# A change to a kernel

A Trainium2 kernel in Tile for eight cores. Each change is traced through the code before it is run; then its result is given, and at the end why.

## The inputs

From the reference program:

~~~python
D_MODEL = 1024
BATCH = 1
SEQ = 2048
DEPTH = 1
GRID_W = 64
CTX_LEN = 256
ROPE_THETA = 10000.0
Q_BLOCK = 128
EPS = 1e-6
MLA_HEADS = 6
MLA_NOPE = 64
MLA_ROPE = 32
MLA_V = 64
MLA_Q_RANK = 256
MLA_KV_RANK = 128
GQA_HEADS = 6
GQA_KV_HEADS = 2
GQA_HEAD_DIM = 64
CONV_WIDTH = 256
D_FF = 4 * D_MODEL
MLA_OUT = MLA_HEADS * MLA_V
GQA_OUT = GQA_HEADS * GQA_HEAD_DIM
MIX_WIDTH = MLA_OUT + GQA_OUT + CONV_WIDTH
GQA_KV_W = GQA_KV_HEADS * GQA_HEAD_DIM
KV_COLS = MLA_KV_RANK + MLA_ROPE + 2 * GQA_KV_W
Q_COLS = MLA_Q_RANK + GQA_HEADS * GQA_HEAD_DIM
IN_COLS = KV_COLS + Q_COLS + 3 * CONV_WIDTH
ALPHA = (2.0 * DEPTH) ** 0.25
BETA = (8.0 * DEPTH) ** -0.25
N_MOD = 6
kernel_name = "hybrid_mla_gqa_shortconv_dit_trunk"
_drawn_inputs = setup_float32
def setup_float32(seed: int = 0) -> dict:
    key = jax.random.key(0)
    ks = jax.random.split(key, 24)
    nrm = jax.random.normal
    f32 = jnp.float32
    d = D_MODEL
    return {
        "x": nrm(ks[0], (BATCH, SEQ, d), f32),
        "c": nrm(ks[1], (BATCH, d), f32),
        "ctx": nrm(ks[2], (BATCH, CTX_LEN, d), f32),
        "c_ctx": nrm(ks[3], (d,), f32),
        "w_ada": nrm(ks[4], (DEPTH, d, N_MOD * d), f32) * (0.5 * d ** -0.5),
        "b_ada": nrm(ks[5], (DEPTH, N_MOD * d), f32) * 0.01,
        "w_in": nrm(ks[6], (DEPTH, d, IN_COLS), f32) * d ** -0.5,
        "g_cq": 1.0 + 0.1 * nrm(ks[7], (DEPTH, MLA_Q_RANK), f32),
        "w_uq": nrm(ks[8], (DEPTH, MLA_Q_RANK, MLA_HEADS * (MLA_NOPE + MLA_ROPE)), f32) * MLA_Q_RANK ** -0.5,
        "g_ckv": 1.0 + 0.1 * nrm(ks[9], (DEPTH, MLA_KV_RANK), f32),
        "w_ukv": nrm(ks[10], (DEPTH, MLA_KV_RANK, MLA_HEADS * (MLA_NOPE + MLA_V)), f32) * MLA_KV_RANK ** -0.5,
        "g_qn": 1.0 + 0.1 * nrm(ks[11], (DEPTH, GQA_HEAD_DIM), f32),
        "g_kn": 1.0 + 0.1 * nrm(ks[12], (DEPTH, GQA_HEAD_DIM), f32),
        "w_conv": nrm(ks[13], (DEPTH, 3, CONV_WIDTH), f32) * 3.0 ** -0.5,
        "w_o": nrm(ks[14], (DEPTH, MIX_WIDTH, d), f32) * (BETA * MIX_WIDTH ** -0.5),
        "ln1_g": 1.0 + 0.1 * nrm(ks[15], (DEPTH, d), f32),
        "ln1_b": 0.02 * nrm(ks[16], (DEPTH, d), f32),
        "w_mlp1": nrm(ks[17], (DEPTH, d, D_FF), f32) * d ** -0.5,
        "w_mlp2": nrm(ks[18], (DEPTH, D_FF, d), f32) * (BETA * D_FF ** -0.5),
        "ln2_g": 1.0 + 0.1 * nrm(ks[19], (DEPTH, d), f32),
        "ln2_b": 0.02 * nrm(ks[20], (DEPTH, d), f32),
    }
def setup_float32(seed=0):
    import zlib
    import numpy as np
    out = dict(_drawn_inputs(seed))
    spreads = {}
    factors = {'ctx': 8.0,
     'c_ctx': 8.0,
     'b_ada': 6.302,
     'g_cq': 8.0,
     'w_uq': 7.373,
     'g_ckv': 8.0,
     'g_qn': 8.0,
     'g_kn': 8.0,
     'ln1_b': 2.875,
     'ln2_b': 2.957}
    for name, (base, spread) in spreads.items():
        noise = np.random.default_rng([zlib.crc32(name.encode()), seed]).standard_normal(out[name].shape)
        drawn = base * np.exp(spread * noise) if base else spread * noise
        out[name] = __import__('jax').numpy.asarray(drawn.astype(out[name].dtype))
    for name, factor in factors.items():
        out[name] = (out[name] * factor).astype(out[name].dtype)
    return out
def setup_inputs():
    return {k: jnp.asarray(v).astype(jnp.bfloat16) for k, v in setup_float32(0).items()}
~~~

## The kernel

This version passes the check below. Parts that the changes do not touch are left out, as marked.

~~~python
import numpy as np
import concourse.bass as bass
import concourse.tile as tile
from concourse import mybir
from concourse.libnrt import PhysicalAddress, get_dma_mask_from_physical, logical_to_physical_core_id
BF = mybir.dt.bfloat16
FH = mybir.dt.float16
F32 = mybir.dt.float32
ACT = mybir.ActivationFunctionType
ALU = mybir.AluOpType
AX = mybir.AxisListType
ALPHA = 2.0 ** 0.25
EPS = 1e-6
ET = mybir.EngineType
S = 2048
RG = [list(range(8))]
def input_shard_spec():
    ax = ("core_a", "core_b", "hbm")
    return {
        "x": (None, ax, None),
        "ctx": (None, ax, None),
        "c": (None, ax),
        "c_ctx": (ax,),
        "w_ada": (None, ax, None),
    }
def _tables():
    pos = np.arange(S)
    row, col = pos // 64, pos % 64
    def cs(dim):
        nf = dim // 4
        inv = 10000.0 ** (-np.arange(nf, dtype=np.float64) / nf)
        ang = np.concatenate([row[:, None] * inv, col[:, None] * inv], axis=-1)
        cos = np.repeat(np.cos(ang), 2, axis=1).T
        sin = np.repeat(np.sin(ang), 2, axis=1).T.copy()
        sin[0::2] *= -1.0
        return cos, sin
    c64, s64 = cs(64)
    c32, s32 = cs(32)
    g = np.stack([np.tile(c64, (2, 1)), np.tile(s64, (2, 1))], axis=1)
    m = np.stack([np.tile(c32, (4, 1)), np.tile(s32, (4, 1))], axis=1)
    return g.astype(np.float16), m.astype(np.float16)
def kernel(tc: tile.TileContext, ins: dict, outs: list) -> None:
# ... lines 43 to 55 left out
    pid = nc.sync.partition_id()
    pidv = nc.gpsimd.partition_id()
    from contextlib import ExitStack
    with ExitStack() as es:
        cp = es.enter_context(tc.sbuf_pool(name="const", bufs=1))
        big = es.enter_context(tc.sbuf_pool(name="big", bufs=1))
        wk = es.enter_context(tc.sbuf_pool(name="wk", bufs=2))
        ps = es.enter_context(tc.psum_pool(name="ps", bufs=1))
        def S1(shape, dt=F32, name="s1"):
            return ps.tile(shape, dt, tag="s1", bufs=2, name=name)
        def S2(shape, dt=F32, name="s2"):
            return ps.tile(shape, dt, tag="s2", bufs=3, name=name)
        def PV(shape, dt=F32, name="pv"):
            return ps.tile(shape, dt, tag="pv", bufs=1, name=name)
        M1 = cp.tile([128, 8, 32], F32, name="M1")
        M2 = cp.tile([128, 8, 32], F32, name="M2")
        KG = big.tile([128, 2, 2304], FH, tag="KG", name="KG")
        KT2 = [big.tile([128, 3, 2304], FH, tag=f"B{i + 1}", name=f"KT{i}") for i in range(2)]
        VG = big.tile([128, 8, 2, 130], FH, tag="VG", name="VG")
        VM = big.tile([128, 8, 2, 390], FH, tag="C", name="VM")
        VCGr = big.tile([32, 8, 130], FH, tag="VCGr", name="VCGr")
        VCMr = big.tile([32, 8, 390], FH, tag="VCMr", name="VCMr")
        HB = cp.tile([128, 10, 4], FH, name="HB")
        man = ExitStack()
        man.enter_context(tc.manual_schedule(engines={ET.PE, ET.Activation, ET.DVE, ET.Pool, ET.SP}))
        ccr = cp.tile([128, 2], BF, name="ccr")
        wada = big.tile([128, 6144], BF, tag="wada", name="wada")
        cstt = cp.tile([128, 3, 128], FH, name="cstt")
        ident = cstt[:, 0, :]
        swp = cstt[:, 1, :]
        xin = big.tile([128, 2, 1024], BF, tag="xin", name="xin")
        zin = big.tile([32, 1024], BF, tag="KTs", name="zin")
        winA = big.tile([128, 8, 1056], BF, tag="A1", name="winA")
        winB = big.tile([128, 8, 768], BF, tag="A2", name="winB")
        winv = ins["w_in"][0].rearrange("(j p) c -> p j c", p=128)
        prA = cp.tile([48, 128], BF, name="prA")
        prC = cp.tile([5, 128], BF, name="prC")
        prB = cp.tile([22, 128], BF, name="prB")
        rg = cp.tile([128, 2, 256], FH, name="rg")
        rm = cp.tile([128, 2, 256], FH, name="rm")
        wukv = cp.tile([128, 768], BF, name="wukv")
        wuq = cp.tile([128, 2, 576], BF, name="wuq")
        nc.scalar.dma_start(ccr[:, 1:2], ins["c_ctx"][:].unsqueeze(1))
        nc.scalar.preload_act_table_set("natural_log_exp_and_others")
        nc.scalar.dma_start(cstt[:], cst_d[:, :, :])
        nc.scalar.dma_start(zin[:], ins["ctx"][0])
        nc.sync.dma_start(ccr[:, 0:1], ins["c"][0, :].unsqueeze(1))
        nc.sync.dma_start(wada[:, 0:2048], ins["w_ada"][0][:, 0:2048])
        nc.sync.dma_start(xin[:], ins["x"][0].rearrange("(t p) d -> p t d", p=128))
        nc.sync.dma_start(prA[:], ins["b_ada"][0].rearrange("(r c) -> r c", c=128))
        nc.sync.dma_start(prC[0:1, :], ins["g_ckv"][:, :])
        nc.sync.dma_start(prC[1:2, 0:64], ins["g_kn"][:, :])
        nc.sync.dma_start(prC[1:2, 64:128], ins["g_kn"][:, :])
        nc.sync.dma_start(prC[2:3, 0:64], ins["g_qn"][:, :])
        w1v = ins["w_mlp1"][0].rearrange("(j p) c -> p j c", p=128)
        w2v = ins["w_mlp2"][0].rearrange("(j p) c -> p j c", p=128)
        warm = cp.tile([128, 512], BF, name="warm")
        nc.vector.memset(warm[:], 1.0)
        epsc = cp.tile([128, 2], F32, name="epsc")
        nc.vector.memset(epsc[:, 0:1], EPS)
        nc.vector.memset(epsc[:, 1:2], EPS / ALPHA ** 2)
        onesf = cp.tile([128, 128], BF, name="onesf")
        nc.vector.memset(onesf[:], 1.0)
        bonesf = cp.tile([128, 128], BF, name="bonesf")
# ... lines 120 to 124 left out
        CC = ccs.enter_context(tc.collective(
            replica_groups=RG,
            shared_outs=[M1[:], M2[:], KG[0:64], KT2[0][0:96], KT2[1][0:96], VG[:], VM[:], VCGr[:], VCMr[:], HB[:]], sems=8))
        def send(k, dst, src, pat):
            return CC.remote_dma_broadcast_einops(dst, src, remote_sem=CC.sems[k], repeat=pat)
        def heat(n):
            w = PV([128, 512], name="wm")
            for _ in range(n):
                nc.tensor.matmul(w[:], lhsT=warm[:, 0:128], rhs=warm[:], start=True, stop=True)
        sc = cp.tile([128, 2], F32, name="sc")
        nc.scalar.activation(sc[:], ccr[:], ACT.Exp, scale=-1.0)
        nc.vector.tensor_scalar(sc[:], sc[:], 1.0, None, op0=ALU.add)
        nc.vector.reciprocal(sc[:], sc[:])
        sh = cp.tile([128, 2], FH, name="sh")
        nc.vector.tensor_tensor(sh[:], sc[:], ccr[:], op=ALU.mult)
        heat(5)
        adp = PV([128, 16, 2], name="adp")
        for t in range(16):
            nc.tensor.matmul(adp[:, t, :], lhsT=wada[:, t * 128:(t + 1) * 128], rhs=sh[:], start=True, stop=True)
        heat(3)
        ads = cp.tile([128, 32], F32, name="ads")
        nc.vector.tensor_copy(ads[:], adp[:].rearrange("p t c -> p (t c)"))
        n = send(0, M1[:], ads[:], "R p f -> S p R f")
        CC.wait_inc(CC.sems[0], n, acquire=[M1[:]])
        nc.vector.memset(winA[0:1, 0, 128:130], 0.0)
        nc.sync.dma_start(winA[:, :, 128:416], winv[:, :, 128:416])
        nc.sync.dma_start(prC[2:3, 64:128], ins["g_qn"][:, :])
        nc.sync.dma_start(prC[3:5, :], ins["g_cq"][0].rearrange("(r c) -> r c", c=128))
        nc.sync.dma_start(rg[:], gtab_d[:, :, bass.ds(pid * 256, 256)])
        nc.sync.dma_start(winA[:, :, 672:1056], winv[:, :, 672:1056])
        nc.sync.dma_start(winA[:, :, 0:128], winv[:, :, 0:128])
# ... lines 156 to 159 left out
        identb = cp.tile([128, 128], BF, name="identb")
        nc.vector.tensor_copy(identb[:], ident)
        PAD16 = 33632256.0
        KTs = big.tile([96, 6, 288], FH, tag="KTs2", name="KTs")
        KGs = big.tile([64, 2, 288], FH, tag="KGs", name="KGs")
        VGs = big.tile([128, 2, 2, 65], FH, tag="VGs", name="VGs")
        VMs = big.tile([128, 2, 6, 65], FH, tag="VMs", name="VMs")
        VCGs = big.tile([32, 2, 65], FH, tag="VCGs", name="VCGs")
        VCMs = big.tile([32, 6, 65], FH, tag="VCMs", name="VCMs")
        QT = big.tile([128, 6, 256], FH, tag="QT", name="QT")
        QG = big.tile([128, 6, 256], FH, tag="QG", name="QG")
        AM = [cp.tile([128, 2, 128], FH, name=f"AM{i}") for i in range(2)]
# ... lines 172 to 179 left out
        def pad(e, K, r0):
            e.memset(K[r0:128].rearrange("p h c -> p (h c)").bitcast(F32), PAD16)
# ... lines 182 to 197 left out
        pT = cp.tile([128, 48], F32, name="pT")
        nc.vector.tensor_copy(pT[:], pps[:, 0:48])
        bT = pT[:, 0:48]
        nc.vector.tensor_scalar(pT[:, 8:16], pT[:, 8:16], 1.0, None, op0=ALU.add)
        heat(7)
        ppc = PV([128, 64], BF, name="ppc")
        nc.tensor.transpose(ppc[:, 0:5], prC[:], identb[0:5, 0:5])
        pC = cp.tile([128, 5], F32, name="pC")
        gqs = cp.tile([128, 3], F32, name="gqs")
        Mx = cp.tile([128, 16, 2], F32, name="Mx")
        nc.vector.tensor_reduce(Mx[:].rearrange("p t c -> p (t c)"), M1[:].rearrange("p r f -> p f r"), AX.X, ALU.add)
        nc.vector.tensor_tensor(Mx[:], Mx[:], bT[:, 0:16].unsqueeze(2).to_broadcast([128, 16, 2]), op=ALU.add)
        uT = big.tile([128, 8, 288], FH, tag="uT", name="uT")
        ct = wk.tile([128, 8, 32], F32, tag="t1", name="ct")
        JO = [0, 4, 1, 5, 2, 6, 3, 7]
        for j in JO:
            tp = tps[j // 4]
            jj = j % 4
            if j < 4:
                nc.vector.tensor_scalar(uT[:, j, 0:256], tp[:, jj, :], Mx[:, 8 + j, 0:1], Mx[:, j, 0:1], op0=ALU.mult, op1=ALU.add)
            else:
                nc.scalar.activation(uT[:, j, 0:256], tp[:, jj, :], ACT.Identity, scale=Mx[:, 8 + j, 0:1], bias=Mx[:, j, 0:1])
            if j == 0:
                nc.vector.tensor_tensor(ct[:], tpc[:], Mx[:, 8:16, 1:2].to_broadcast([128, 8, 32]), op=ALU.mult)
                nc.vector.tensor_tensor(uT[:, :, 256:288], ct[:], Mx[:, 0:8, 1:2].to_broadcast([128, 8, 32]), op=ALU.add)
        def proj(ps_ap, c0, n, rows=288):
            for k, j in enumerate(JO):
                l = winA[:, j, c0:c0 + n] if c0 < 1056 else winB[:, j, c0 - 1056:c0 - 1056 + n]
                nc.tensor.matmul(ps_ap, lhsT=l, rhs=uT[:, j, 0:rows], start=(k == 0), stop=(k == 7))
        def square(pp, rows):
            sq = wk.tile([128, rows], BF, tag="sq", bufs=3, name="sq")
            nc.scalar.activation(sq[:], pp, ACT.Square)
            return sq
        def stat(sqs, onesm, rows, mk):
            st = mk([128, rows], name="st")
            for i, sq in enumerate(sqs):
                nc.tensor.matmul(st[:], lhsT=onesm, rhs=sq[:], start=(i == 0), stop=(i == len(sqs) - 1))
            return st
        def rstd(st, n, rows):
            r = wk.tile([128, rows], F32, tag="rstd", bufs=3, name="rstd")
            nc.scalar.activation(r[:], st[:], ACT.Ln, scale=1.0 / n, bias=epsc[:, 0:1])
            nc.scalar.activation(r[:], r[:], ACT.Exp, scale=-0.5)
            return r
# ... lines 241 to 247 left out
        def vgt(t):
            nn = 128 if t < 2 else 32
            for j in range(8):
                nc.tensor.matmul(vg[0:nn, t, :], lhsT=uT[:, j, t * 128:t * 128 + nn], rhs=winA[:, j, 288:416], start=(j == 0), stop=(j == 7))
        def sendK(k, K, Ks):
            n1 = send(k, K[:, :, 0:2048].rearrange("p h (r c) -> p h r c", r=8), Ks[:, :, 0:256], "R p h f -> S p h R f")
            n2 = send(k, K[:, :, 2048:2304].rearrange("p h (r c) -> p h r c", r=8), Ks[:, :, 256:288], "R p h f -> S p h R f")
            CC.wait_inc(CC.sems[k], n1 + n2, acquire=[K])
        def sendV(k, V, Vs, VCr, VCs):
            n1 = send(k, V[:].rearrange("p r t c -> p r (t c)"), Vs[:].rearrange("p t h c -> p (t h c)"), "R p f -> S p R f")
            n2 = send(k, VCr[:], VCs[:].rearrange("p h c -> p (h c)"), "R p f -> S p R f")
            CC.wait_inc(CC.sems[k], n1 + n2, acquire=[V[:], VCr[:]])
        VCG = big.tile([128, 2, 130], FH, tag="VCG", name="VCG")
        VCM = big.tile([128, 2, 390], FH, tag="VCM", name="VCM")
# ... lines 262 to 265 left out
        def gq_proj(jj):
            if jj == 2:
                gqp[2] = S2([128, 256], name="gq2")[:]
            proj(gqp[jj], 672 + jj * 128, 128, rows=256)
            sqq.append(square(gqp[jj], 256))
        gqn = [None] * 3
        rq_ = [None] * 3
        def gq_fin(jj, st):
            rq_[jj] = rstd(st, 64, 256)
        def gq_nrm(jj):
            gqn[jj] = wk.tile([128, 256], FH, tag="gqn", bufs=2, name="gqn")
            nc.vector.scalar_tensor_tensor(gqn[jj][:], gqp[jj], gqs[:, 0:1], rq_[jj][:], op0=ALU.mult, op1=ALU.mult)
        def gq_rope(jj):
            rq = S2([128, 256], name="rq")
            nc.tensor.matmul(rq[:], lhsT=swp, rhs=gqn[jj][:], start=True, stop=True)
            t1 = wk.tile([128, 256], F32, tag="t1", name="t1")
            t2 = wk.tile([128, 256], F32, tag="t2", name="t2")
            nc.gpsimd.tensor_tensor(t1[:], gqn[jj][:], rg[:, 0, :], op=ALU.mult)
            nc.vector.tensor_tensor(t2[:], rq[:], rg[:, 1, :], op=ALU.mult)
            for i in range(2):
                q = slice(i * 64, i * 64 + 64)
                nc.vector.tensor_tensor(QG[0:64, jj * 2 + i, :], t1[q], t2[q], op=ALU.add)
# ... lines 288 to 290 left out
        gkn = wk.tile([128, 288], FH, tag="gkn", bufs=1, name="gkn")
        nc.vector.scalar_tensor_tensor(gkn[:], gk[:], pC[:, 1:2], r_g[:], op0=ALU.mult, op1=ALU.mult)
        vgt(0)
        st0 = stat([sqq[0]], bonesf[:], 256, S2)
        rot = PV([128, 256], name="rot")
        nc.tensor.matmul(rot[:], lhsT=swp, rhs=gkn[:, 0:256], start=True, stop=True)
        t1 = wk.tile([128, 256], F32, tag="t1", name="t1")
        t2 = wk.tile([128, 256], F32, tag="t2", name="t2")
# ... lines 299 to 312 left out
        vgt(2)
        st1 = stat([sqq[1]], bonesf[:], 256, PV)
        nc.scalar.copy(VCGs[:, :, 0:64], vg[0:32, 2, :].rearrange("p (h c) -> p h c", h=2))
        gq_fin(1, st1)
        nc.scalar.copy(VGs[:, :, :, 0:64], vg[:, 0:2, :].rearrange("p t (h c) -> p t h c", h=2))
        gq_rope(0)
# ... lines 319 to 321 left out
        nc.sync.dma_start(wada[:, 2048:6144], ins["w_ada"][0][:, 2048:6144])
        nc.sync.dma_start(prB[0:6, :], ins["w_conv"][0].rearrange("w (r c) -> (w r) c", c=128))
        nc.sync.dma_start(prB[6:14, :], ins["ln1_g"][0].rearrange("(r c) -> r c", c=128))
        nc.sync.dma_start(prB[14:22, :], ins["ln1_b"][0].rearrange("(r c) -> r c", c=128))
        gq_nrm(1)
        gq_proj(2)
        gq_rope(1)
        st2 = stat([sqq[2]], bonesf[:], 256, PV)
        gq_fin(2, st2)
        ck = S2([128, 288], name="ck")
        proj(ck[:], 0, 128)
        sqc = square(ck[:], 288)
        ckn = big.tile([128, 288], FH, tag="ckn", name="ckn")
        nc.scalar.copy(ckn[:], ck[:])
        pk = wk.tile([128, 288], FH, tag="pk", bufs=1, name="pk")
        kps = wk.tile([96, 288], FH, tag="kps", bufs=1, name="kps")
        kpr = wk.tile([96, 288], FH, tag="kpr", bufs=1, name="kpr")
        wuv = wukv[:].rearrange("p (h c) -> p h c", c=128)[:, :, 64:128]
        cqn = big.tile([128, 2, 256], FH, tag="cqn", name="cqn")
        X = {}
        def m_stat():
            stc = stat([sqc], onesf[:], 288, PV)
            X["rc"] = rstd(stc, 128, 288)
        def m_kp():
            kp = S2([128, 288], name="kp")
            for jj in range(2):
                for a in range(4):
                    nc.tensor.matmul(kp[32 * a:32 * a + 32, :], lhsT=winA[:, 2 * a + jj, 128:160], rhs=uT[:, 2 * a + jj, 0:288], start=(jj == 0), stop=(jj == 1))
            nc.scalar.copy(pk[:], kp[:])
        def m_ckn():
            nc.vector.scalar_tensor_tensor(ckn[:], ckn[:], pC[:, 0:1], X["rc"][:], op0=ALU.mult, op1=ALU.mult)
        def m_kpr():
            rot2 = PV([128, 256], name="rot2")
            kp2 = S2([128, 288], name="kp2")
            nc.tensor.matmul(kp2[64:96, :], lhsT=cstt[:, 2, 0:32], rhs=pk[:], start=True, stop=True)
            nc.tensor.matmul(rot2[64:96, :], lhsT=cstt[:, 2, 32:64], rhs=pk[:, 0:256], start=True, stop=True)
            nc.scalar.copy(kps[64:96], kp2[64:96, :])
            u1 = wk.tile([96, 256], F32, tag="t1", name="u1")
            u2 = wk.tile([96, 256], F32, tag="t2", name="u2")
            nc.gpsimd.tensor_tensor(u1[64:96], kps[64:96, 0:256], rm[64:96, 0, :], op=ALU.mult)
            nc.vector.tensor_tensor(u2[64:96], rot2[64:96, :], rm[64:96, 1, :], op=ALU.mult)
            nc.vector.tensor_tensor(kpr[64:96, 0:256], u1[64:96], u2[64:96], op=ALU.add)
            nc.scalar.copy(kpr[64:96, 256:288], kps[64:96, 256:288])
        def m_kn(h):
            kn = S2([128, 288], name="kn")
            for a in range(2):
                c = (h + a) * 128
                nc.tensor.matmul(kn[64 * a:64 * a + 64, :], lhsT=wukv[:, c:c + 64], rhs=ckn[:], start=True, stop=True)
            for a in range(2):
                nc.scalar.copy(KTs[0:64, h + a, :], kn[64 * a:64 * a + 64, :])
        def m_pe(i):
            nc.scalar.copy(KTs[64:96, 3 * i:3 * i + 3, :], kpr[64:96, :].unsqueeze(1).to_broadcast([32, 3, 288]))
            sendK(3 + 2 * i, KT2[i][0:96], KTs[:, 3 * i:3 * i + 3, :])
        def m_vp(t):
            nn = 128 if t < 2 else 32
            vp = S2([128, 6, 64], name="vp")
            nc.tensor.matmul(vp[0:nn], lhsT=ckn[:, t * 128:t * 128 + nn], rhs=wuv, start=True, stop=True)
            nc.scalar.copy(VMs[:, t, :, 0:64] if t < 2 else VCMs[:, :, 0:64], vp[0:nn])
        def m_v():
            sendV(4, VM, VMs, VCMr, VCMs)
            for i in range(4):
                nc.sync.dma_start(VCM[32 * i:32 * i + 32, :, :], VCMr[:].rearrange("p (t i) c -> p t i c", i=4)[:, :, i, :])
        def q_cq(i):
            cqp[i] = S2([128, 256], name="cq")[:]
            proj(cqp[i], 416 + i * 128, 128, rows=256)
            X["sq%d" % i] = square(cqp[i], 256)
            nc.scalar.copy(cqn[:, i, :], cqp[i])
        def q_stat():
            stq = stat([X["sq0"], X["sq1"]], onesf[:], 256, PV)
            X["rq"] = rstd(stq, 256, 256)
        def q_cqn():
            for i in range(2):
                nc.vector.scalar_tensor_tensor(cqn[:, i, :], cqn[:, i, :], gqs[:, 1 + i:2 + i], X["rq"][:], op0=ALU.mult, op1=ALU.mult)
        mixT = big.tile([128, 8, 256], FH, tag="mixT", name="mixT")
        prx = big.tile([128, 2, 258], FH, name="prx")
        pr = prx[:, :, 1:257]
        cbs = big.tile([128, 2, 256], FH, name="cbs")
        chs = [None, None]
        def conv_a(j):
            a = S2([128, 256], name="cva")
            proj(a[:], 1056 + j * 128, 128, rows=256)
            chs[j] = wk.tile([128, 256], FH, tag="sq", bufs=3, name="chs")
            nc.scalar.copy(chs[j][:], a[:])
        def conv_b(j):
            a = S2([128, 256], name="cvc")
            proj(a[:], 1568 + j * 128, 128, rows=256)
            nc.scalar.copy(pr[:, j, :], a[:])
            nc.gpsimd.tensor_tensor(pr[:, j, :], pr[:, j, :], chs[j][:], op=ALU.mult)
        def conv_c(j):
            b = S2([128, 256], name="cvb")
            proj(b[:], 1312 + j * 128, 128, rows=256)
            nc.scalar.copy(cbs[:, j, :], b[:])
        def halo():
            hal = cp.tile([128, 2, 2], FH, name="hal")
            nc.gpsimd.tensor_copy(hal[:, 0, :], pr[:, :, 0])
            nc.gpsimd.tensor_copy(hal[:, 1, :], pr[:, :, 255])
            n = send(7, HB[:, 1:9, :], hal[:].rearrange("p a b -> p (a b)"), "R p f -> S p R f")
            CC.wait_inc(CC.sems[7], n, acquire=[HB[:]])
        ad2 = {}
        def ada2(q):
            if q == 0:
                ad2["p"] = S2([128, 32], name="adp2")
                ad2["s"] = cp.tile([128, 32], F32, name="ads2")
            for t in range(q * 16, q * 16 + 16):
                nc.tensor.matmul(ad2["p"][:, t:t + 1], lhsT=wada[:, 2048 + t * 128:2048 + (t + 1) * 128], rhs=sh[:, 0:1], start=True, stop=True)
            if q == 1:
                nc.scalar.copy(ad2["s"][:], ad2["p"][:])
                n = send(6, M2[:], ad2["s"][:], "R p f -> S p R f")
                CC.wait_inc(CC.sems[6], n, acquire=[M2[:]])
        def mq(h):
            qp = S2([128, 256], name="qp")
            for i in range(2):
                for a in range(2):
                    c = (h + a) * 96
                    nc.tensor.matmul(qp[64 * a:64 * a + 64, :], lhsT=wuq[:, i, c:c + 64], rhs=cqn[:, i, :], start=(i == 0), stop=(i == 1))
            for a in range(2):
                nc.scalar.copy(QT[0:64, h + a, :], qp[64 * a:64 * a + 64, :])
        qr = {}
        def mq_pe(h, nh):
            qp = S2([128, 256], name="qpe")
            for i in range(2):
                for a in range(nh):
                    c = (h + a) * 96 + 64
                    nc.tensor.matmul(qp[32 * a:32 * a + 32, :], lhsT=wuq[:, i, c:c + 32], rhs=cqn[:, i, :], start=(i == 0), stop=(i == 1))
            qr[h] = wk.tile([128, 256], FH, tag="gqn", bufs=2, name="qr")
            nc.scalar.copy(qr[h][0:32 * nh], qp[0:32 * nh, :])
        def mq_rope(h, nh):
            n = 32 * nh
            rq = S2([128, 256], name="rqm")
            nc.tensor.matmul(rq[0:n, :], lhsT=swp[0:n, 0:n], rhs=qr[h][0:n, :], start=True, stop=True)
            t1 = wk.tile([128, 256], F32, tag="t1", name="t1")
            t2 = wk.tile([128, 256], F32, tag="t2", name="t2")
            nc.gpsimd.tensor_tensor(t1[0:n], qr[h][0:n, :], rm[0:n, 0, :], op=ALU.mult)
            nc.vector.tensor_tensor(t2[0:n], rq[0:n, :], rm[0:n, 1, :], op=ALU.mult)
            for a in range(nh):
                r = slice(32 * a, 32 * a + 32)
                nc.gpsimd.tensor_tensor(QT[64:96, h + a, :], t1[r], t2[r], op=ALU.add)
        W = {}
        def load(nm, tag, shape, src):
            W[nm] = big.tile(shape, BF, tag=tag, name=nm)
            nc.sync.dma_start(W[nm][:], src)
        pB = cp.tile([128, 22], F32, name="pB")
        def params2():
            pps2 = S2([128, 64], BF, name="pps2")
            nc.tensor.transpose(pps2[:, 0:22], prB[:], identb[0:22, 0:22])
            nc.scalar.copy(pB[:], pps2[:, 0:22])
        Mv = cp.tile([128, 32], F32, name="Mv")
        uA = cp.tile([128, 8], F32, name="uA")
        uB = cp.tile([128, 8], F32, name="uB")
        Mvh = cp.tile([128, 32], FH, name="Mvh")
        def mods():
            nc.gpsimd.tensor_tensor(M2[:, 0:4], M2[:, 0:4], M2[:, 4:8], op=ALU.add)
            nc.gpsimd.tensor_tensor(M2[:, 0:2], M2[:, 0:2], M2[:, 2:4], op=ALU.add)
            nc.gpsimd.tensor_tensor(Mv[:], M2[:, 0], M2[:, 1], op=ALU.add)
            nc.gpsimd.tensor_tensor(Mv[:], Mv[:], pT[:, 16:48], op=ALU.add)
            nc.gpsimd.tensor_copy(Mvh[:, 8:32], Mv[:, 8:32])
            nc.gpsimd.tensor_scalar(Mvh[:, 0:8], Mv[:, 0:8], 1.0 / ALPHA, None, op0=ALU.mult)
            t14 = cp.tile([128, 8], F32, name="t14")
            nc.gpsimd.tensor_scalar(t14[:], Mv[:, 16:24], 1.0, None, op0=ALU.add)
            nc.gpsimd.tensor_tensor(uA[:], t14[:], pB[:, 6:14], op=ALU.mult)
            nc.gpsimd.tensor_tensor(uB[:], t14[:], pB[:, 14:22], op=ALU.mult)
            nc.gpsimd.tensor_tensor(uB[:], uB[:], Mv[:, 8:16], op=ALU.add)
        rows = {}
        mrow = nc.dram_tensor("mrow", [2, 1024], FH)
        def bcrow(i, ci, nm):
            rows[nm] = big.tile([128, 1024], FH, tag=nm, name=nm)
            nc.sync.dma_start(mrow[i, :].rearrange("(j p) -> p j", p=128), Mvh[:, ci * 8:ci * 8 + 8])
            nc.sync.dma_start(rows[nm][:], mrow[i, :].partition_broadcast(128))
        def conv_pool():
            nc.gpsimd.tensor_copy(prx[:, :, 0], HB[:, bass.ds(pidv, 1), 2:4].rearrange("p o c -> p (o c)"))
            nc.gpsimd.tensor_copy(prx[:, :, 257], HB[:, bass.ds(pidv + 2, 1), 0:2].rearrange("p o c -> p (o c)"))
            for j in range(2):
                acc = wk.tile([128, 256], F32, tag="t1", name="acc")
                tmp = wk.tile([128, 256], F32, tag="t2", name="tmp")
                nc.gpsimd.tensor_scalar(acc[:], prx[:, j, 0:256], pB[:, j:j + 1], None, op0=ALU.mult)
                for w in range(1, 3):
                    nc.gpsimd.tensor_scalar(tmp[:], prx[:, j, w:w + 256], pB[:, 2 * w + j:2 * w + j + 1], None, op0=ALU.mult)
                    nc.gpsimd.tensor_tensor(acc[:], acc[:], tmp[:], op=ALU.add)
                nc.gpsimd.tensor_tensor(mixT[:, 6 + j, :], acc[:], cbs[:, j, :], op=ALU.mult)
        def fold(eng, w, a, row):
            eng.tensor_tensor(w[:, a, :].bitcast(FH), w[:, a, :], rows[row][:], op=ALU.mult)
        def load_early():
            load("wo", "A2", [128, 8, 1024], ins["w_o"][0].rearrange("(j p) c -> p j c", p=128))
        def load_ln():
            W["lnr"] = big.tile([128, 4, 1024], BF, tag="VCMr", name="lnr")
            for i, nm in enumerate(["ln1_g", "ln1_b", "ln2_g", "ln2_b"]):
                nc.sync.dma_start(W["lnr"][:, i, :], ins[nm][0].partition_broadcast(128))
            for i in range(2):
                nc.gpsimd.tensor_scalar(W["lnr"][:, i, :].bitcast(FH), W["lnr"][:, i, :], ALPHA, None, op0=ALU.mult)
        T = {}
        def at(step, f, *args):
            T.setdefault(step, []).append((f, args))
# ... lines 514 to 542 left out
        O = big.tile([128, 2, 768], FH, tag="uT", name="O")
        order = list(range(6, 12)) + list(range(6))
        def hd(h):
            if h >= 6:
                g = h - 6
                return QG, g, KG, g // 3, 64, VG, VCG, g // 3
            return QT, h, KT2[h // 3], h % 3, 96, VM, VCM, h
        mxs = {}
        dq = []
        def p1_chunk(n):
# ... lines 553 to 557 left out
            if c6 == 0:
                mxs[idx] = wk.tile([128, 2, 3], F32, tag="mx", bufs=3, name="mx")
# ... lines 560 to 565 left out
            if idx == 11 and c == 2:
                A = AM[t]
                nm = wk.tile([128, 2], F32, tag="nm", bufs=3, name="nm")
# ... lines 569 to 571 left out
            elif c6 == 5:
                A = AM[0 if kd == 64 else 1]
                nm = wk.tile([128, 2], F32, tag="nm", bufs=3, name="nm")
# ... lines 575 to 579 left out
        def p1_fin(idx):
            if idx >= 12:
                return
            Q, qi, K, ki, kd, _, _, _ = hd(order[idx])
            A = AM[0 if kd == 64 else 1]
            mt = S2([128, 2, 128], name="mt")
            for t in range(2):
                nc.tensor.matmul(mt[:, t, :], lhsT=A[:, t, :], rhs=ident, start=True, stop=True)
            nc.scalar.copy(Q[kd:kd + 2, qi, :], mt[kd:kd + 2].rearrange("p t c -> p (t c)"))
        def p1_fin11(t):
            mt = S2([128, 128], name="mt")
            nc.tensor.matmul(mt[:], lhsT=AM[t][:, t, :], rhs=ident, start=True, stop=True)
            nc.scalar.copy(QT[96:98, order[11], t * 128:(t + 1) * 128], mt[96:98, :])
        LEAD = 9
        NS = 12
        Ps = {}
        pvs = {}
        def pv_group(idx, g):
# ... lines 598 to 602 left out
            P = Ps[idx]
# ... lines 604 to 608 left out
            if g == 8:
                pe = wk.tile([128, 2, 65], F32, tag="pe", name="pe")
                nc.scalar.copy(pe[:], pv[:])
                rc = wk.tile([128, 2], F32, tag="rc", name="rc")
                dq.append(lambda: nc.vector.reciprocal(rc[:], pe[:, :, 64]))
                def onorm():
                    for t in range(2):
                        nc.vector.tensor_scalar(O[:, t, h * 64:h * 64 + 64], pe[:, t, 0:64], rc[:, t:t + 1], None, op0=ALU.mult)
                dq.append(onorm)
        def tail_pair(j):
            tp = S2([128, 256], FH, name="tpo")
            for t in range(2):
                nc.tensor.transpose(tp[:, t * 128:(t + 1) * 128], O[:, t, j * 128:(j + 1) * 128], ident)
            nc.scalar.copy(mixT[:, j, :], tp[:])
        jorder = [6, 7, 3, 4, 5, 0, 1, 2]
        X["u2T"] = big.tile([128, 8, 256], FH, tag="KTs2", name="u2T")
        ys = []
        mvs = [wk.tile([128, 4], F32, tag="bmv", name="bmv") for t in range(2)]
        zns = [big.tile([128, 1024], FH, tag="zn%d" % t, name="zn") for t in range(2)]
        def y_new(t):
            ys.append(S1([128, 1024], name="y"))
        def y_part(t, c, k):
            cs_ = slice(c * 512, (c + 1) * 512)
            if k == 0:
                nc.tensor.matmul(ys[t][:, cs_], lhsT=identb[:], rhs=xin[:, t, cs_], start=True, stop=False)
            else:
                j = jorder[k - 1]
                nc.tensor.matmul(ys[t][:, cs_], lhsT=mixT[:, j, t * 128:(t + 1) * 128], rhs=W["wo"][:, j, cs_].bitcast(FH), start=False, stop=(k == 8))
        def stats(y, mv, st, ec):
            nc.vector.bn_aggr(mv[:, 0:2], st[:])
            nc.scalar.activation(mv[:, 2:3], mv[:, 1:2], ACT.Ln, bias=epsc[:, ec:ec + 1])
            nc.scalar.activation(mv[:, 3:4], mv[:, 2:3], ACT.Exp, scale=-0.5)
        def norm_v(t):
            for c in range(2):
                cs_ = slice(c * 512, (c + 1) * 512)
                nc.vector.tensor_scalar(zns[t][:, cs_], ys[t][:, cs_], mvs[t][:, 0:1], mvs[t][:, 3:4], op0=ALU.subtract, op1=ALU.mult)
        def norm(t, y, mv, dst):
            nc.vector.scalar_tensor_tensor(mv[:, 2:3], mv[:, 0:1], -1.0, mv[:, 3:4], op0=ALU.mult, op1=ALU.mult)
            nc.vector.tensor_scalar(dst[0], y[:, 0:512], mv[:, 0:1], mv[:, 3:4], op0=ALU.subtract, op1=ALU.mult)
            nc.scalar.activation(dst[1], y[:, 512:1024], ACT.Identity, scale=mv[:, 3:4], bias=mv[:, 2:3])
        def ustage(t, halves=(0, 1)):
            q = slice(t * 128, (t + 1) * 128)
            for half in halves:
                tp = S2([128, 4, 128], FH, name="tpu")
                for jj in range(4):
                    j = half * 4 + jj
                    nc.tensor.transpose(tp[:, jj, :], zns[t][:, j * 128:(j + 1) * 128], ident)
                for jj in range(4):
                    j = half * 4 + jj
                    if half:
                        nc.scalar.activation(X["u2T"][:, j, q], tp[:, jj, :], ACT.Identity, scale=uA[:, j:j + 1], bias=uB[:, j:j + 1])
                    else:
                        nc.vector.tensor_scalar(X["u2T"][:, j, q], tp[:, jj, :], uA[:, j:j + 1], uB[:, j:j + 1], op0=ALU.mult, op1=ALU.add)
        def axrow(t):
            nc.gpsimd.tensor_tensor(X["ax1"][:, t, :], zns[t][:], W["lnr"][:, 0, :].bitcast(FH), op=ALU.mult)
            nc.gpsimd.tensor_tensor(X["ax1"][:, t, :], X["ax1"][:, t, :], W["lnr"][:, 1, :].bitcast(FH), op=ALU.add)
        def mlp1(f, q0, qn):
            wt = W["w1q%d" % (f // 8)]
            fo = (f % 8) * 128
            hp = S2([128, 256], name="hp")
            for j in range(8):
                nc.tensor.matmul(hp[:, 0:qn], lhsT=wt[:, j, fo:fo + 128], rhs=X["u2T"][:, j, q0:q0 + qn], start=(j == 0), stop=(j == 7))
            rl = wk.tile([128, 256], BF, tag="rl", bufs=3, name="rl")
            nc.scalar.activation(rl[:, 0:qn], hp[:, 0:qn], ACT.Relu)
            if qn == 128 and q0 == 0 and f >= 2:
                nc.scalar.activation(X["rT"][f // 16][:, f % 16, 0:128], rl[:, 0:128], ACT.Square)
                return
            nc.vector.tensor_tensor(X["rT"][f // 16][:, f % 16, q0:q0 + qn], rl[:, 0:qn], rl[:, 0:qn], op=ALU.mult)
        def bns(t):
            st = wk.tile([128, 2, 6], F32, tag="bst", name="bst")
            for c in range(2):
                nc.vector.bn_stats(st[:, c, :], ys[t][:, c * 512:(c + 1) * 512])
            return st
        TS = [(t, i, list(range(4 * g, min(4 * g + 4, 18)))) for t in range(2) for i in (10, 11) for g in range(5)]
        def tail_step(n):
            if n >= len(TS):
                return
            t, i, kts = TS[n]
            Q, qi, K, ki, kd, _, _, _ = hd(order[i])
            if t == 0 and kts[0] == 0:
                Ps[i] = big.tile([128, 18, 256], FH, tag="P", bufs=2, name="P")
            s = S2([128, 4, 128], name="sT")
            for e, kt in enumerate(kts):
                nc.tensor.matmul(s[:, e, :], lhsT=K[:, ki, kt * 128:(kt + 1) * 128], rhs=Q[:, qi, t * 128:(t + 1) * 128], start=True, stop=True)
            nc.scalar.activation(Ps[i][:, kts[0]:kts[-1] + 1, t * 128:(t + 1) * 128], s[:, 0:len(kts), :], ACT.Exp)
        def tail_pv(n):
# ... lines 695 to 705 left out
            if kts[-1] == 17:
                rc = wk.tile([128, 2], F32, tag="rc", name="rc")
                nc.vector.reciprocal(rc[:, 0:1], pv[:, 64:65])
                nc.vector.tensor_scalar(O[:, t, h * 64:h * 64 + 64], pv[:, 0:64], rc[:, 0:1], None, op0=ALU.mult)
        def tail_tile(j, t, cpy=nc.vector.tensor_copy):
            tp = S2([128, 128], FH, name="tpo")
            nc.tensor.transpose(tp[:], O[:, t, j * 128:(j + 1) * 128], ident)
            cpy(mixT[:, j, t * 128:(t + 1) * 128], tp[:])
        if True:
            PRO = {
# ... lines 716 to 731 left out
            for step in range(10 * 9 + 2):
# ... lines 733 to 735 left out
                if idx < 10:
                    h = order[idx]
                    Q, qi, K, ki, kd, _, _, _ = hd(h)
                    if g == 0:
                        Ps[idx] = big.tile([128, 18, 256], FH, tag="P", bufs=2, name="P")
# ... lines 741 to 761 left out
            yq = [(t, c, k) for t in range(2) for k in range(8) for c in range(2)]
            for n in range(2, 22):
# ... lines 764 to 775 left out
                if n >= 3:
                    for _ in range(2):
                        if yq and (yq[0][0] == 0 or n >= 14):
                            y_part(*yq.pop(0))
                if n == 9:
                    tail_pair(order[8] // 2)
                if n == 13:
                    tail_tile(2, 0)
                if n == 14:
                    y_part(0, 0, 8)
                    y_part(0, 1, 8)
                    st0 = bns(0)
                    nc.vector.bn_aggr(mvs[0][:, 0:2], st0[:])
                if n == 17:
                    nc.scalar.activation(mvs[0][:, 2:3], mvs[0][:, 1:2], ACT.Ln, bias=epsc[:, 1:2])
                    nc.scalar.activation(mvs[0][:, 3:4], mvs[0][:, 2:3], ACT.Exp, scale=-0.5)
                    norm_v(0)
            while yq:
                y_part(*yq.pop(0))
        load("w1q2", "C", [128, 8, 1024], w1v[:, :, 2048:3072])
        load("w1q3", "B2", [128, 8, 1024], w1v[:, :, 3072:4096])
        X["ax1"] = big.tile([128, 2, 1024], FH, tag="QT", name="ax1")
        X["rT"] = [big.tile([128, 16, 256], BF, tag="P", bufs=2, name="rT") for _ in range(2)]
# ... lines 799 to 802 left out
        y_part(1, 0, 8)
        y_part(1, 1, 8)
        st1 = wk.tile([128, 2, 6], F32, tag="bst", name="bst")
        nc.vector.bn_stats(st1[:, 0, :], ys[1][:, 0:512])
        mlp1(0, 0, 128)
        nc.vector.bn_stats(st1[:, 1, :], ys[1][:, 512:1024])
        nc.vector.bn_aggr(mvs[1][:, 0:2], st1[:])
        mlp1(1, 0, 128)
        mlp1(2, 0, 128)
        nc.scalar.activation(mvs[1][:, 2:3], mvs[1][:, 1:2], ACT.Ln, bias=epsc[:, 1:2])
        nc.scalar.activation(mvs[1][:, 3:4], mvs[1][:, 2:3], ACT.Exp, scale=-0.5)
        mlp1(3, 0, 128)
        norm_v(1)
# ... lines 816 to 837 left out
        OUTs = big.tile([128, 2, 1024], BF, tag="mixT", name="OUTs")
        OUTr = [big.tile([128, 8, 1024], BF, tag=g, name="OUTr") for g in ("C", "B2")]
        zf = big.tile([128, 1024], F32, tag="xin", name="zf")
        for t in range(2):
            y = S1([128, 1024], name="y2")
            st = wk.tile([128, 4, 6], F32, tag="bst", name="bst")
            mv = wk.tile([128, 4], F32, tag="bmv", name="bmv")
# ... lines 845 to 860 left out
            def zg(lo, hi):
                nc.vector.scalar_tensor_tensor(zf[:, lo:hi], zf[:, lo:hi], mv[:, 0:1], W["lnr"][:, 2, lo:hi], op0=ALU.subtract, op1=ALU.mult)
            def zo(lo, hi):
                nc.vector.scalar_tensor_tensor(OUTs[:, t, lo:hi], zf[:, lo:hi], mv[:, 3:4], W["lnr"][:, 3, lo:hi], op0=ALU.mult, op1=ALU.add)
# ... lines 865 to 888 left out
        PC = [slice(256 * k, 256 * k + 256) for k in range(4)]
        with tc.collective(replica_groups=RG, shared_outs=[OUTr[1][:]], sems=4) as cl:
            for arm in tc.SwitchCoreId([ET.Pool, ET.SP, ET.Activation], n=128):
# ... lines 892 to 898 left out
                else:
# ... lines 900 to 904 left out
                    for c, cs_ in enumerate(PC):
                        cl.wait_inc(cl.sems[c], tot, acquire=[OUTr[1][:, 1:8, cs_]])
                        e = nc.sync if c % 2 else nc.scalar
                        e.dma_start(ov[1][:, 0, cs_], OUTs[:, 1, cs_])
# ... lines 909 to 911 left out
~~~

## The check

Each version is built for the chip and then run in the instruction-level simulator with its race detector on. The run must end, and the outputs must be finite and agree with the reference within bounds. A version can fail by a data race, a semaphore race, a deadlock, NaN or inf, wrong values, a read of memory that it has not written, or a refusal by the build. The simulator fills memory that was never written with NaN and refuses most reads of bytes that still belong to an earlier tile. Tile gives a tile its slot at its first write; tiles of one tag take their slots in the order in which the code first writes them, while other ready work may be reordered; a deadlock over slots is found when the kernel is built.

## Change 1, to the kernel above

~~~diff
--- before.py
+++ after.py
@@ -19,9 +19,6 @@
     return {
         "x": (None, ax, None),
         "ctx": (None, ax, None),
-        "c": (None, ax),
-        "c_ctx": (ax,),
-        "w_ada": (None, ax, None),
     }
 def _tables():
     pos = np.arange(S)
@@ -67,8 +64,8 @@
             return ps.tile(shape, dt, tag="s2", bufs=3, name=name)
         def PV(shape, dt=F32, name="pv"):
             return ps.tile(shape, dt, tag="pv", bufs=1, name=name)
-        M1 = cp.tile([128, 8, 32], F32, name="M1")
-        M2 = cp.tile([128, 8, 32], F32, name="M2")
+        M1 = cp.tile([128, 8, 4], F32, name="M1")
+        M2 = cp.tile([128, 8, 4], F32, name="M2")
         KG = big.tile([128, 2, 2304], FH, tag="KG", name="KG")
         KT2 = [big.tile([128, 3, 2304], FH, tag=f"B{i + 1}", name=f"KT{i}") for i in range(2)]
         VG = big.tile([128, 8, 2, 130], FH, tag="VG", name="VG")
@@ -78,8 +75,8 @@
         HB = cp.tile([128, 10, 4], FH, name="HB")
         man = ExitStack()
         man.enter_context(tc.manual_schedule(engines={ET.PE, ET.Activation, ET.DVE, ET.Pool, ET.SP}))
-        ccr = cp.tile([128, 2], BF, name="ccr")
-        wada = big.tile([128, 6144], BF, tag="wada", name="wada")
+        ccr = cp.tile([128, 8, 2], BF, name="ccr")
+        wada = big.tile([128, 8, 768], BF, tag="wada", name="wada")
         cstt = cp.tile([128, 3, 128], FH, name="cstt")
         ident = cstt[:, 0, :]
         swp = cstt[:, 1, :]
@@ -95,12 +92,13 @@
         rm = cp.tile([128, 2, 256], FH, name="rm")
         wukv = cp.tile([128, 768], BF, name="wukv")
         wuq = cp.tile([128, 2, 576], BF, name="wuq")
-        nc.scalar.dma_start(ccr[:, 1:2], ins["c_ctx"][:].unsqueeze(1))
+        nc.scalar.dma_start(ccr[:, :, 1], ins["c_ctx"][:].rearrange("(j p) -> p j", p=128))
         nc.scalar.preload_act_table_set("natural_log_exp_and_others")
         nc.scalar.dma_start(cstt[:], cst_d[:, :, :])
         nc.scalar.dma_start(zin[:], ins["ctx"][0])
-        nc.sync.dma_start(ccr[:, 0:1], ins["c"][0, :].unsqueeze(1))
-        nc.sync.dma_start(wada[:, 0:2048], ins["w_ada"][0][:, 0:2048])
+        nc.sync.dma_start(ccr[:, :, 0], ins["c"][0].rearrange("(j p) -> p j", p=128))
+        adv = ins["w_ada"][0].rearrange("(j p) c -> p j c", p=128)
+        nc.sync.dma_start(wada[:, :, 0:256], adv[:, :, bass.ds(pid * 256, 256)])
         nc.sync.dma_start(xin[:], ins["x"][0].rearrange("(t p) d -> p t d", p=128))
         nc.sync.dma_start(prA[:], ins["b_ada"][0].rearrange("(r c) -> r c", c=128))
         nc.sync.dma_start(prC[0:1, :], ins["g_ckv"][:, :])
@@ -131,18 +129,19 @@
             w = PV([128, 512], name="wm")
             for _ in range(n):
                 nc.tensor.matmul(w[:], lhsT=warm[:, 0:128], rhs=warm[:], start=True, stop=True)
-        sc = cp.tile([128, 2], F32, name="sc")
+        sc = cp.tile([128, 8, 2], F32, name="sc")
         nc.scalar.activation(sc[:], ccr[:], ACT.Exp, scale=-1.0)
         nc.vector.tensor_scalar(sc[:], sc[:], 1.0, None, op0=ALU.add)
         nc.vector.reciprocal(sc[:], sc[:])
-        sh = cp.tile([128, 2], FH, name="sh")
+        sh = cp.tile([128, 8, 2], FH, name="sh")
         nc.vector.tensor_tensor(sh[:], sc[:], ccr[:], op=ALU.mult)
         heat(5)
-        adp = PV([128, 16, 2], name="adp")
-        for t in range(16):
-            nc.tensor.matmul(adp[:, t, :], lhsT=wada[:, t * 128:(t + 1) * 128], rhs=sh[:], start=True, stop=True)
+        adp = PV([128, 2, 2], name="adp")
+        for t in range(2):
+            for j in range(8):
+                nc.tensor.matmul(adp[:, t, :], lhsT=wada[:, j, t * 128:(t + 1) * 128], rhs=sh[:, j, :], start=(j == 0), stop=(j == 7))
         heat(3)
-        ads = cp.tile([128, 32], F32, name="ads")
+        ads = cp.tile([128, 4], F32, name="ads")
         nc.vector.tensor_copy(ads[:], adp[:].rearrange("p t c -> p (t c)"))
         n = send(0, M1[:], ads[:], "R p f -> S p R f")
         CC.wait_inc(CC.sems[0], n, acquire=[M1[:]])
@@ -205,8 +204,7 @@
         pC = cp.tile([128, 5], F32, name="pC")
         gqs = cp.tile([128, 3], F32, name="gqs")
         Mx = cp.tile([128, 16, 2], F32, name="Mx")
-        nc.vector.tensor_reduce(Mx[:].rearrange("p t c -> p (t c)"), M1[:].rearrange("p r f -> p f r"), AX.X, ALU.add)
-        nc.vector.tensor_tensor(Mx[:], Mx[:], bT[:, 0:16].unsqueeze(2).to_broadcast([128, 16, 2]), op=ALU.add)
+        nc.vector.tensor_tensor(Mx[:], M1[:].rearrange("p r (t c) -> p (r t) c", c=2), bT[:, 0:16].unsqueeze(2).to_broadcast([128, 16, 2]), op=ALU.add)
         uT = big.tile([128, 8, 288], FH, tag="uT", name="uT")
         ct = wk.tile([128, 8, 32], F32, tag="t1", name="ct")
         JO = [0, 4, 1, 5, 2, 6, 3, 7]
@@ -319,7 +317,7 @@
         sendV(2, VG, VGs, VCGr, VCGs)
         for i in range(4):
             nc.sync.dma_start(VCG[32 * i:32 * i + 32, :, :], VCGr[:].rearrange("p (t i) c -> p t i c", i=4)[:, :, i, :])
-        nc.sync.dma_start(wada[:, 2048:6144], ins["w_ada"][0][:, 2048:6144])
+        nc.sync.dma_start(wada[:, :, 256:768], adv[:, :, bass.ds(pid * 512 + 2048, 512)])
         nc.sync.dma_start(prB[0:6, :], ins["w_conv"][0].rearrange("w (r c) -> (w r) c", c=128))
         nc.sync.dma_start(prB[6:14, :], ins["ln1_g"][0].rearrange("(r c) -> r c", c=128))
         nc.sync.dma_start(prB[14:22, :], ins["ln1_b"][0].rearrange("(r c) -> r c", c=128))
@@ -420,10 +418,11 @@
         ad2 = {}
         def ada2(q):
             if q == 0:
-                ad2["p"] = S2([128, 32], name="adp2")
-                ad2["s"] = cp.tile([128, 32], F32, name="ads2")
-            for t in range(q * 16, q * 16 + 16):
-                nc.tensor.matmul(ad2["p"][:, t:t + 1], lhsT=wada[:, 2048 + t * 128:2048 + (t + 1) * 128], rhs=sh[:, 0:1], start=True, stop=True)
+                ad2["p"] = S2([128, 4], name="adp2")
+                ad2["s"] = cp.tile([128, 4], F32, name="ads2")
+            for t in range(q * 2, q * 2 + 2):
+                for j in range(8):
+                    nc.tensor.matmul(ad2["p"][:, t:t + 1], lhsT=wada[:, j, 256 + t * 128:256 + (t + 1) * 128], rhs=sh[:, j, 0:1], start=(j == 0), stop=(j == 7))
             if q == 1:
                 nc.scalar.copy(ad2["s"][:], ad2["p"][:])
                 n = send(6, M2[:], ad2["s"][:], "R p f -> S p R f")
@@ -470,10 +469,7 @@
         uB = cp.tile([128, 8], F32, name="uB")
         Mvh = cp.tile([128, 32], FH, name="Mvh")
         def mods():
-            nc.gpsimd.tensor_tensor(M2[:, 0:4], M2[:, 0:4], M2[:, 4:8], op=ALU.add)
-            nc.gpsimd.tensor_tensor(M2[:, 0:2], M2[:, 0:2], M2[:, 2:4], op=ALU.add)
-            nc.gpsimd.tensor_tensor(Mv[:], M2[:, 0], M2[:, 1], op=ALU.add)
-            nc.gpsimd.tensor_tensor(Mv[:], Mv[:], pT[:, 16:48], op=ALU.add)
+            nc.gpsimd.tensor_tensor(Mv[:], M2[:].rearrange("p r t -> p (r t)"), pT[:, 16:48], op=ALU.add)
             nc.gpsimd.tensor_copy(Mvh[:, 8:32], Mv[:, 8:32])
             nc.gpsimd.tensor_scalar(Mvh[:, 0:8], Mv[:, 0:8], 1.0 / ALPHA, None, op0=ALU.mult)
             t14 = cp.tile([128, 8], F32, name="t14")
@@ -629,23 +625,10 @@
             ys.append(S1([128, 1024], name="y"))
         def y_part(t, c, k):
             cs_ = slice(c * 512, (c + 1) * 512)
-            if k == 0:
-                nc.tensor.matmul(ys[t][:, cs_], lhsT=identb[:], rhs=xin[:, t, cs_], start=True, stop=False)
-            else:
-                j = jorder[k - 1]
-                nc.tensor.matmul(ys[t][:, cs_], lhsT=mixT[:, j, t * 128:(t + 1) * 128], rhs=W["wo"][:, j, cs_].bitcast(FH), start=False, stop=(k == 8))
-        def stats(y, mv, st, ec):
-            nc.vector.bn_aggr(mv[:, 0:2], st[:])
-            nc.scalar.activation(mv[:, 2:3], mv[:, 1:2], ACT.Ln, bias=epsc[:, ec:ec + 1])
-            nc.scalar.activation(mv[:, 3:4], mv[:, 2:3], ACT.Exp, scale=-0.5)
+            j = jorder[k]
+            nc.tensor.matmul(ys[t][:, cs_], lhsT=mixT[:, j, t * 128:(t + 1) * 128], rhs=W["wo"][:, j, cs_].bitcast(FH), start=(k == 0), stop=(k == 7))
         def norm_v(t):
-            for c in range(2):
-                cs_ = slice(c * 512, (c + 1) * 512)
-                nc.vector.tensor_scalar(zns[t][:, cs_], ys[t][:, cs_], mvs[t][:, 0:1], mvs[t][:, 3:4], op0=ALU.subtract, op1=ALU.mult)
-        def norm(t, y, mv, dst):
-            nc.vector.scalar_tensor_tensor(mv[:, 2:3], mv[:, 0:1], -1.0, mv[:, 3:4], op0=ALU.mult, op1=ALU.mult)
-            nc.vector.tensor_scalar(dst[0], y[:, 0:512], mv[:, 0:1], mv[:, 3:4], op0=ALU.subtract, op1=ALU.mult)
-            nc.scalar.activation(dst[1], y[:, 512:1024], ACT.Identity, scale=mv[:, 3:4], bias=mv[:, 2:3])
+            nc.vector.tensor_scalar(zns[t][:], zns[t][:], mvs[t][:, 0:1], mvs[t][:, 3:4], op0=ALU.subtract, op1=ALU.mult)
         def ustage(t, halves=(0, 1)):
             q = slice(t * 128, (t + 1) * 128)
             for half in halves:
@@ -674,11 +657,10 @@
                 nc.scalar.activation(X["rT"][f // 16][:, f % 16, 0:128], rl[:, 0:128], ACT.Square)
                 return
             nc.vector.tensor_tensor(X["rT"][f // 16][:, f % 16, q0:q0 + qn], rl[:, 0:qn], rl[:, 0:qn], op=ALU.mult)
-        def bns(t):
-            st = wk.tile([128, 2, 6], F32, tag="bst", name="bst")
-            for c in range(2):
-                nc.vector.bn_stats(st[:, c, :], ys[t][:, c * 512:(c + 1) * 512])
-            return st
+        def zstat(t, c, st):
+            cs_ = slice(c * 512, (c + 1) * 512)
+            nc.vector.tensor_tensor(zns[t][:, cs_], ys[t][:, cs_], xin[:, t, cs_], op=ALU.add)
+            nc.vector.bn_stats(st[:, c, :], zns[t][:, cs_])
         TS = [(t, i, list(range(4 * g, min(4 * g + 4, 18)))) for t in range(2) for i in (10, 11) for g in range(5)]
         def tail_step(n):
             if n >= len(TS):
@@ -759,7 +741,7 @@
                 if g == 3 and idx >= 3 and idx % 2 == 1:
                     tail_pair(order[idx - 3] // 2)
             assert not pend, pend
-            yq = [(t, c, k) for t in range(2) for k in range(8) for c in range(2)]
+            yq = [(t, c, k) for t in range(2) for k in range(7) for c in range(2)]
             for n in range(2, 22):
                 tail_step(n)
                 if n == 2:
@@ -777,16 +759,19 @@
                     for _ in range(2):
                         if yq and (yq[0][0] == 0 or n >= 14):
                             y_part(*yq.pop(0))
-                if n == 9:
+                if n == 7:
                     tail_pair(order[8] // 2)
                 if n == 13:
                     tail_tile(2, 0)
                 if n == 14:
-                    y_part(0, 0, 8)
-                    y_part(0, 1, 8)
-                    st0 = bns(0)
+                    y_part(0, 0, 7)
+                    y_part(0, 1, 7)
+                    st0 = wk.tile([128, 2, 6], F32, tag="bst", name="bst")
+                    zstat(0, 0, st0)
+                if n == 16:
+                    zstat(0, 1, st0)
                     nc.vector.bn_aggr(mvs[0][:, 0:2], st0[:])
-                if n == 17:
+                if n == 19:
                     nc.scalar.activation(mvs[0][:, 2:3], mvs[0][:, 1:2], ACT.Ln, bias=epsc[:, 1:2])
                     nc.scalar.activation(mvs[0][:, 3:4], mvs[0][:, 2:3], ACT.Exp, scale=-0.5)
                     norm_v(0)
@@ -800,12 +785,12 @@
         tail_tile(2, 1, nc.scalar.copy)
         ustage(0, (1,))
         axrow(0)
-        y_part(1, 0, 8)
-        y_part(1, 1, 8)
+        y_part(1, 0, 7)
+        y_part(1, 1, 7)
         st1 = wk.tile([128, 2, 6], F32, tag="bst", name="bst")
-        nc.vector.bn_stats(st1[:, 0, :], ys[1][:, 0:512])
+        zstat(1, 0, st1)
         mlp1(0, 0, 128)
-        nc.vector.bn_stats(st1[:, 1, :], ys[1][:, 512:1024])
+        zstat(1, 1, st1)
         nc.vector.bn_aggr(mvs[1][:, 0:2], st1[:])
         mlp1(1, 0, 128)
         mlp1(2, 0, 128)
~~~

### Trace

1. Hunks in order.
 - `input_shard_spec`: drops `c`, `c_ctx` and `w_ada`, so each core holds them whole.
 - `M1`, `M2`: [128,8,32] to [128,8,4] F32, const pool.
 - `ccr` [128,8,2], `wada` [128,8,768].
 - Loads: `ccr[:, :, 1]` on the Activation queue, `ccr[:, :, 0]` and `wada[:, :, 0:256]` on SP at column `pid * 256`.
 - `sc`, `sh` [128,8,2]; `adp` [128,2,2] in PSUM tag pv; `ads` [128,4]; semaphore 0.
 - `Mx`: the reduction goes, one add remains.
 - The second `wada` load: columns 256:768 from `pid * 512 + 2048`.
 - `ada2`: [128,4] in tag s2, accumulated over j; semaphore 6.
 - `mods`: three adds become one.
 - `y_part`: the identity step goes, k runs 0..7; `stats`, `norm` and `bns` are deleted; `norm_v` works in place on `zns`; `zstat` is added.
 - Tail: `yq` over 7 k's, `tail_pair` at n=7, statistics at n=14, 16 and 19; the t=1 statistics after the loop.

2. Does the contraction index agree between both operands? `ins["c"][0].rearrange("(j p) -> p j", p=128)` puts element 128j+p at `ccr[p, j, 0]`. `adv` is `"(j p) c -> p j c"`, so `wada[p, j, :]` holds row 128j+p. For t=0, j=0 the matmul contracts rows 0..127; j=3 rows 384..511; j=7 rows 896..1023. All 1024 rows are summed inside the core, where formerly each core contributed 128 rows and the receiver summed. The shard removal supplies the missing rows.

3. Bounds and size. Core 0 reads columns 0..255 and core 7 reads 1792..2047. The later load reads 2048..2559 on core 0 and 5632..6143 on core 7, ending at 6144 exactly. `pid` comes from `nc.sync` and both dynamic DMAs are issued by `nc.sync`. `wada` stays at 8·768·2 = 12288 bytes per partition; `ccr`, `sc` and `sh` grow by tens of bytes while M1 and M2 each shrink from 1024 to 128 bytes.

4. Do the interleaved `ccr` writes collide? The two DMAs write alternate 2-byte elements: bytes 4j..4j+1 for c and 4j+2..4j+3 for c_ctx. No byte is common. `sc` reads all 16 elements, and both halves are written first under the name `ccr`. The Trainium skill's DMA page allows a non-contiguous last dimension, at one descriptor per element: 8 per partition, so 1024 in all, far below 65,535 per engine. The operands are legal and only slow.

5. PSUM groups in `adp`. t=0 runs j=0..7 with start at 0 and stop at 7, then t=1 starts in the same bank. The PSUM page of the Trainium skill says a first matmul clears written bits over the whole bank and keeps the data. Group t=0 has already ended, so its sum survives. If the groups interleaved, this would fail; the loop nest has j innermost, so they do not. `ada2` is alike: q=0 does t=0,1 and q=1 does t=2,3, each group closing before the next, with `wada` columns 256+128t up to 768.

6. Does the gathered layout give the right chunk? Core r writes 4 floats at `M1[:, r, :]`, index 2t+c. Flattening `"p r (t c) -> p (r t) c"` has a uniform step of 2, and chunk 2r+t is w_ada columns 256r+128t. Core 0 gives chunks 0,1; core 4 gives 8,9 (the first scale chunks); core 7 gives 14,15. That matches `bT[:, 0:16]` and the reads `Mx[:, 8 + j, ...]`. The rank must equal `pid`: the kept halo code places sends at `HB[:, 1:9, :]` by rank and reads `pidv` and `pidv + 2` as its neighbours, which is meaningful only if they agree.

7. M2: core r's four floats are chunks 4r..4r+3 of the 32 from column 2048, added to `pT[:, 16:48]`. All operands of this Pool add are SBUF F32 with 32 elements. M2 is acquired by `CC.wait_inc(CC.sems[6], ...)` in `ada2`, and the removed adds carried no explicit wait. `n` comes from `send`, so the count follows the new shape.

8. `y_part` by hand. `yq` has 28 entries. For t=0, two pops per n from 3: n=3 is k=0 (j=6), n=5 is j=3, n=7 is k=4 (j=5), n=8 is j=0, n=9 is k=6 (j=1). Then k=7 (j=2) is at n=14, after `tail_tile(2, 0)` at 13. Is `mixT[:, 1]` written before n=9? `tail_pair(order[8] // 2)` is `tail_pair(1)`, now issued at n=7, ahead of the n=9 pops in code order. Leaving it at n=9 would have put it after them, so the move is needed and sufficient on this side.

9. Does `tail_pair(1)` at n=7 find heads 2 and 3 in `O`? They are idx 8 and 9. The main loop runs to step 91, two beyond idx 9's last group, and `assert not pend` closes it. Their `onorm` goes through `dq`; its draining lies in left-out lines, as do any fold lines for `wo` in the tail. The two-step excess suggests that only idx 9's last entries can remain at n=2, with five trips before n=7. This is not proved by a printed line and remains the residual risk.

10. For t=1, pops begin at n=14 and end at n=20: 14 entries, two a trip. Each c half of `ys[t]` is 512 fp32, one bank, with start at k=0 (j=6) and stop at k=7 (j=2), issued after the loop and after `tail_tile(2, 1, ...)`. No group lacks its start although the identity matmul is gone.

11. `zstat`: `ys` in PSUM plus `xin` in SBUF to `zns` in SBUF, so only one PSUM input on VectorE, and a fp16 SBUF write. The residual formerly entered by PE is added once here for each t and c. `bn_stats` reads those same 512 fp16 columns and writes `st[:, c, :]`. Both halves precede `bn_aggr`: n=14 and 16 for t=0; either side of `mlp1(0, 0, 128)` for t=1.

12. `norm_v` in place: input and output are the same full address range, not shifted, so the half-split hazard of two-port mode, which the Trainium skill's VectorE page describes for partial overlap, does not arise. It comes after both halves and after Ln/Exp at n=19. For t=1 the printed `norm_v(1)` follows the Exp. Rounding y to fp16 before normalising costs about 2^-11 relative, in a value that was stored as fp16 anyway.

13. Lifetimes. `xin` is now last read by `zstat(1, 1, st1)`, and `zf` of the same tag is first written in the later final loop. `ys` is last read by `zstat`, earlier than before, so S1 slots free sooner. Tag bst has two slots: st0, st1, then the final `st`, in code order.

14. Are the deleted helpers still called? The printed `bns(0)` call is replaced. No printed line calls `stats` or `norm`, and the final loop normalises through `zg` and `zo`. A call in a left-out line would refuse the build, but nothing printed points to one.

15. Weighing: indices, bounds, groups and lifetimes all close. The riskiest new access is the read of `mixT[:, 1]` at n=9, closed on its writing side by `tail_pair` at n=7, with the `dq` drain unseen. The forecast is a pass.

Verdict before the run: it passes the check (chance of passing: 80 in 100).

### Result

The version passed the check.

## Why change 1 passed

A near version read memory that it had not written, or went out of bounds:

~~~text
concourse.bass_interp.WorkerFailure: Worker process crashed during simulation: 1 (exit code 1), 2 (exit code 1), 4 (exit code 1), 5 (exit code 1), 6 (exit code 1), 7 (exit code 1), 8 (exit code 1)
Worker 1 raised RuntimeError: Attempt to read data for sbuf tensor mixT_452 (id: 79) accessed memory that's uninitialized
(The other workers' errors are in this exception's `raised`, and on stderr.)
~~~

From that version to this one:

~~~diff
--- before.py
+++ after.py
@@ -760,5 +760,5 @@
                         if yq and (yq[0][0] == 0 or n >= 14):
                             y_part(*yq.pop(0))
-                if n == 9:
+                if n == 7:
                     tail_pair(order[8] // 2)
                 if n == 13:
~~~

The place that could most easily have broken is the read of `mixT[:, 1]`. With the identity step gone, `y_part` uses `j = jorder[k]`, so each projection read popped from `yq` comes one trip earlier. Two pops a trip from n=3 put k=6, which is `jorder[6]` = 1, at n=9. The only printed tail write of that slice is `tail_pair(order[8] // 2)`, that is `tail_pair(1)`, and it stands after the pops in the loop body.

In the kernel before the change, k=0 was the identity matmul and `jorder[k - 1]` gave j=1 at k=7, popped at n=10, one trip after `if n == 9:`. The extra step protected it.

`if n == 7:` puts the write ahead of the n=9 pops. The near version differs only in keeping `if n == 9:`, and it stopped with "Attempt to read data for sbuf tensor mixT_452 (id: 79) accessed memory that's uninitialized". The message names the tensor, not the slice; the only line that differs moves the write of `mixT[:, 1]`, so the unwritten read is that of j=1 at n=9.

The rule comes from the code and the message: a read traced before any write of those bytes reads unwritten memory, because nothing earlier exists to wait for.

On a chip. No chip run of this version is shown, and a pass in the simulator leaves that open.

The trace in hindsight. Two details are false, and neither bears on the verdict. Step 1 says that three adds in `mods` become one, but the diff removes four. Step 7 says that the count follows the new shape, but each sender's push adds a fixed amount to the semaphore whatever the shape, so the count is right because it is taken from `send`. Step 8 decided it: 28 entries, two a trip from n=3, give j=1 at n=9, and it stated that leaving `tail_pair` at n=9 would put the write after the read. The near run agrees. Step 9 rested on left-out lines, the draining of `dq` and the group code that fills `O` for heads 2 and 3; the pass settles that in the simulator `O` is ready by n=7. Step 14's doubt about calls to the deleted helpers in left-out lines is settled too, since the build accepted the kernel. Step 6's inference that rank equals `pid` is borne out by the agreeing values.

To carry over. When a change removes a step from a queue that a loop pops at a fixed rate, recount at which trip each remaining entry reads its buffer, and check that the write of that slice still stands earlier in the code, including its place within the same trip.
